# A change to a kernel

A Trainium2 kernel in Tile. Each change is traced through the code before it is run; then its result is given, and at the end why.

## The inputs

From the reference program:

~~~python
D_MODEL = 1024
BATCH = 1
SEQ = 256
DEPTH = 4
N_MIXERS = 3
D_FF = 2816
EPS = 1e-6
GDN_HEADS = 8
GDN_DK = 128
GDN_DV = 128
GDN_CONV = 4
GDN_CHUNK = 64
SC_WIDTH = 3
NSA_HEADS = 16
NSA_KV_HEADS = 4
NSA_GROUP = NSA_HEADS // NSA_KV_HEADS
NSA_DH = 64
CMP_BLOCK = 32
CMP_STRIDE = 16
CMP_HIDDEN = 256
SLC_BLOCK = 64
SLC_TOPK = 16
N_LOCAL = 2
WINDOW = 512
NSA_Q_BLOCK = 32
ROPE_THETA = 10000.0
NEG = -1e30
FORCE = 1e9
N_GDN = (DEPTH + 2) // 3
N_SC = (DEPTH + 1) // 3
N_NSA = DEPTH // 3
kernel_name = "hybrid_gdn_shortconv_nsa_macaron"
~~~

The reference program's inputs, by name, type and shape:

~~~text
x: float32 [1, 256, 1024]
positions: int32 [1, 256]
ffn_norm: float32 [4, 2, 1024]
ffn_w_gate_up: float32 [4, 2, 1024, 5632]
ffn_w_down: float32 [4, 2, 2816, 1024]
mixer_norm: float32 [4, 1024]
gdn_w_in: float32 [2, 1024, 4112]
gdn_conv_w: float32 [2, 4, 3072]
gdn_A_log: float32 [2, 8]
gdn_dt_bias: float32 [2, 8]
gdn_out_norm: float32 [2, 128]
gdn_w_out: float32 [2, 1024, 1024]
sc_w_in: float32 [1, 1024, 3072]
sc_conv_w: float32 [1, 3, 1024]
sc_w_out: float32 [1, 1024, 1024]
nsa_w_in: float32 [1, 1024, 2608]
nsa_q_norm: float32 [1, 64]
nsa_k_norm: float32 [1, 3, 64]
nsa_cmp_pe: float32 [1, 2, 32, 64]
nsa_cmp_w1: float32 [1, 2, 2048, 256]
nsa_cmp_b1: float32 [1, 2, 256]
nsa_cmp_w2: float32 [1, 2, 256, 64]
nsa_cmp_b2: float32 [1, 2, 64]
nsa_w_out: float32 [1, 1024, 1024]
~~~

## The kernel

This version passes the check below. Parts that the changes do not touch are left out, as marked.

~~~python
from contextlib import ExitStack
import concourse.bass as bass
import concourse.tile as tile
from concourse import mybir
from concourse._compat import with_exitstack
F32 = mybir.dt.float32
F32R = mybir.dt.float32r
BF16 = mybir.dt.bfloat16
I32 = mybir.dt.int32
AF = mybir.ActivationFunctionType
OP = mybir.AluOpType
AX = mybir.AxisListType
D = 1024
S = 256
DFF = 2816
KT = D // 128
FT = DFF // 128
EPS = 1e-6
ROPE_THETA = 10000.0
PI, TWO_PI = 3.1415925, 6.283185307179586
# ... lines 21 to 26 stand in the diff
        self.nc = tc.nc
        self.raw_pool = ctx.enter_context(tc.tile_pool(name="raw", bufs=self.LOADS))
        self.part_pool = ctx.enter_context(tc.tile_pool(name="parts", bufs=self.ROOM))
        self.srcs, self.halves, self.last, self.kept = [], [], {}, set()
        self.raw, self.parts = {}, {}
        self.loaded = self.high = self.low = self.retired = self.freed = 0
    def add(self, srcs, halves):
        first, piece = len(self.srcs), len(self.halves) // 2
        self.srcs += srcs
        for n, view in halves:
            self.last[first + n] = len(self.halves)
            self.halves.append((first + n, view))
        return list(range(piece, len(self.halves) // 2))
    def keep(self, srcs):
        first = len(self.srcs)
        self.srcs += srcs
        self.kept.update(range(first, len(self.srcs)))
        return list(range(first, len(self.srcs)))
    def plain(self, c):
        return self.raw[c]
    def release(self, c):
        self.kept.remove(c)
        self.last[c] = -1
        self.free()
    def free(self):
        while self.freed < self.loaded and self.freed not in self.kept and self.last[self.freed] < self.low:
# ... lines 53 to 55 left out
    def view(t, dims):
# ... lines 57 to 60 left out
        return t[:, :n].rearrange(f"p ({' '.join(names)}) -> p {' '.join(names)}", **dict(zip(names, dims)))
    def load(self):
        while self.loaded < min(self.freed + self.LOADS, len(self.srcs)):
            src = self.srcs[self.loaded]
            raw = self.view(self.raw_pool.tile([128, 2048], F32, name="raw"), src.shape[1:])
# ... lines 66 to 81 left out
        raw = self.half(g)
# ... lines 83 to 93 left out
    def ahead(self, i, engine=None):
        while self.high < min(2 * i + 2, len(self.halves), self.retired + self.ROOM):
# ... lines 96 to 100 left out
        while self.low < self.high:
# ... lines 102 to 112 left out
def kernel_body(ctx, tc, plan, a, out):
    nc = tc.nc
    ctx.enter_context(tc.manual_schedule())
    const = ctx.enter_context(tc.tile_pool(name="const", bufs=1))
    big = ctx.enter_context(tc.tile_pool(name="big", bufs=1))
    work = ctx.enter_context(tc.tile_pool(name="work", bufs=2))
    psum = ctx.enter_context(tc.tile_pool(name="psum", bufs=1, space=bass.MemoryType.PSUM))
    W = Weights(tc, ctx)
    def bank(tag="acc"):
        return psum.tile([128, 512], F32, name=tag, tag=tag, bufs=4)
    def mid():
        return bank("mid")
    def b8(dt, name, shape=(KT, S)):
        return big.tile([128, *shape], dt, name=name, tag="b8", bufs=10)
    def t2(name, shape=(2, S), dt=F32):
        return work.tile([128, *shape], dt, name=name, tag="t2", bufs=8)
    def add_pairs(w):
        w = w.rearrange("(k p) (t n) -> p k t n", p=128, t=2)
        ids = []
        for c in range(0, w.shape[3], 256):
            ids += W.add([w[:, h:h + 4, :, c:c + 256] for h in (0, 4)],
                         [(h, lambda r, s=s: r[:, :, :, s * 128:(s + 1) * 128]) for s in range(2) for h in range(2)])
        return ids
    def add_rows(w, rows):
        w = w.rearrange("(k p) n -> p k n", p=128)
        ids = []
        for c in range(0, rows // 128, 2):
            ids += W.add([w[:, c:c + 2]], [(0, lambda r, s=s: r[:, s:s + 1]) for s in range(2)])
        return ids
    def add_cols(w, c0, n):
        w = w.rearrange("(k p) n -> p k n", p=128)
        ids = []
        for c in range(c0, c0 + n, 512):
            ids += W.add([w[:, h:h + 4, c:c + 512] for h in (0, 4)],
                         [(h, lambda r, s=s: r[:, :, s * 256:(s + 1) * 256]) for s in range(2) for h in range(2)])
        return ids
    def add_wide(w, c):
        w = w.rearrange("(k p) n -> p k n", p=128)
        return W.add([w[:, h:h + 4, c:c + 512] for h in (0, 4)],
                     [(h, lambda r, s=s: r[:, 2 * s:2 * s + 2]) for h in range(2) for s in range(2)])
    steps = []
    for kind, layer, i in plan:
        if kind == "ffn":
# ... lines 156 to 164 stand in the diff
            steps.append((add_wide(w, 1536), add_wide(w, 2048), add_wide(w, 0), add_cols(w, 1024, 512),
                          add_wide(w, 512), W.keep([w1[0, 0], w1[0, 1]]), W.keep([w1[1, 0], w1[1, 1]]),
                          add_rows(a["nsa_w_out"][i], D)))
        if kind == "sc":
            w = a["sc_w_in"][i]
            steps.append((add_pairs(w[:, D:]), add_cols(w, 0, D), add_rows(a["sc_w_out"][i], D)))
    xin = b8(F32, "xin", (2, D))
    norm_rows = t2("norm_rows", (128,))[:96]
    nc.sync.dma_start(norm_rows[:64], a["ffn_norm"].rearrange("l i (k p) -> (l i k) p", p=128))
    nc.scalar.dma_start(norm_rows[64:], a["mixer_norm"].rearrange("l (k p) -> (l k) p", p=128))
    for c in range(0, D, 512):
        nc.sync.dma_start(xin[:, :, c:c + 512], a["x"][0, :, c:c + 512].rearrange("(t p) d -> p t d", p=128))
    W.load()
    ij = const.tile([128, 128], I32, name="ij")
    nc.gpsimd.iota(ij, pattern=[[1, 128]], base=0, channel_multiplier=-1)
    ident = const.tile([128, 128], F32, name="ident")
    nc.vector.tensor_scalar(ident, ij, 0.0, None, op0=OP.is_equal)
    ones = const.tile([128, 128], F32, name="ones")
    nc.vector.memset(ones, 1.0)
    neghalf = const.tile([128, 16], F32, name="neghalf")
    nc.vector.memset(neghalf, -0.5)
    def busy(times):
        p = mid()
        for _ in range(times):
            nc.tensor.matmul(p[:, :128], ones, ident, start=True, stop=True)
    x = const.tile([128, KT, S], F32, name="x")
# ... lines 191 to 197 left out
    def norm_start():
        n = Normed()
        n.hi, n.lo = b8(F32R, "xhi"), b8(F32R, "xlo")
        n.sq = b8(F32, "sq")
# ... lines 202 to 216 left out
    def norm_sums(n):
# ... lines 218 to 220 left out
        n.r = work.tile([128, 2], F32, name="rcol")
        nc.vector.tensor_scalar(n.r, p[:, :2], 1.0 / D, EPS, op0=OP.mult, op1=OP.add)
        nc.gpsimd.tensor_tensor(n.r, n.r, neghalf[:, :2], op=OP.pow)
    def norm_rows(n):
# ... lines 225 to 227 left out
        p = bank()[:, :S]
        nc.tensor.matmul(p, ones, dg, start=True, stop=True)
        W.lo()
        n.rb = work.tile([128, S], F32, name="rb")
# ... lines 232 to 238 left out
    def rest(steps):
        while True:
            try:
                next(steps)
# ... lines 243 to 253 left out
    def add_rows_steps(pieces, inputs, ktiles, scale, next_col, engine=None):
        outs = [pair("mid") for _ in range(4)]
        nn = None
        for q, j in enumerate(pieces):
            last = q == len(pieces) - 1
# ... lines 259 to 261 left out
            for kk, m in ([(kk, m) for m in range(0, KT, 2) for kk in range(2)] if last else
# ... lines 263 to 265 left out
                for s in range(2):
                    sl = slice((m + s) * 128, (m + s + 1) * 128)
                    mm3(outs[m // 2][:, s], (hi[:, sl], lo[:, sl]), inputs(k), k == 0 and s == 0, k == ktiles - 1)
                if last and kk == 1:
                    nc.vector.scalar_tensor_tensor(x[:, m:m + 2], outs[m // 2], scale, x[:, m:m + 2],
# ... lines 271 to 313 left out
    def dense(j, n):
        acc = pair()
# ... lines 316 to 320 left out
    def two_first(pieces, n):
        accs = [dense(pieces[0], n), pair()]
        W.use(pieces[1])
        for k in range(KT):
# ... lines 325 to 328 left out
            if k == 5:
                norm_rows(n)
                W.ahead(pieces[0] + 3)
            two_cols(pieces[1], accs[1], [k], n)
        W.retire(pieces[1])
        W.ahead(pieces[1] + 3)
        return accs
    def ffn(pieces, n, next_col, loads):
        gu, dn = pieces
        hh, hl = [], []
        def tail(m, acc):
# ... lines 340 to 350 left out
            if m % 8 == 0:
                hh.append(b8(F32R, "hhi"))
                hl.append(b8(F32R, "hlo"))
# ... lines 354 to 357 left out
        accs = two_first(gu, n)
        for m in range(2):
            tail(m, accs[m])
        for m in range(2, FT):
            acc = dense(gu[m], n)
# ... lines 363 to 373 left out
    def sc(pieces, n, next_col):
        cx, bs, outs = pieces
        sc_consts()
        y = b8(F32, "sc_y")
        zh, zl = b8(F32R, "sc_zh"), b8(F32R, "sc_zl")
        def tail(m, acc, rb2):
# ... lines 380 to 388 left out
            for j in (1, 2):
                w = sc_taps[:, (2 - j) * 8 + m:(2 - j) * 8 + m + 1]
                nc.vector.scalar_tensor_tensor(yc[:, j:], c[:, :S - j], w, yc[:, j:], op0=OP.mult, op1=OP.add)
            W.lo()
            nc.gpsimd.tensor_mul(y[:, m], yc, n.rb)
        accs = two_first(cx, n)
        rb2 = work.tile([128, S], F32, name="rb2", bufs=1)
        nc.vector.tensor_mul(rb2, n.rb, n.rb)
        for m in range(2):
            tail(m, accs[m], rb2)
        for m in range(2, KT):
            tail(m, dense(cx[m], n), rb2)
        for m in range(0, KT, 2):
            acc = dense(bs[m // 2], n)
# ... lines 403 to 410 left out
        return add_rows_out(outs, lambda k: (zh[:, k], zl[:, k]), KT, 1.0, next_col)
# ... lines 412 to 414 left out
    dram = ctx.enter_context(tc.tile_pool(name="dram", bufs=1, space=bass.MemoryType.DRAM))
    def small(name, shape, dt=F32):
        return work.tile([128, *shape], dt, name=name, bufs=1)
    def gdn_masks():
# ... lines 419 to 444 left out
        if not hasattr(G, "identb"):
# ... lines 446 to 450 left out
    def gdn_loads(g, i):
# ... lines 452 to 454 left out
        nc.gpsimd.dma_start(wab, a["gdn_w_in"][i, :, 4 * D:].rearrange("(k p) n -> p k n", p=128))
        g.rows = small("adt", (2, 8))
        for t, x in enumerate(("gdn_A_log", "gdn_dt_bias")):
            src = a[x][i]
            nc.gpsimd.dma_start(g.rows[:, t], bass.AP(tensor=src.tensor, offset=src.offset, ap=[[0, 128], [1, 8]]))
        g.on = small("onorm", (1,))
        nc.gpsimd.dma_start(g.on, a["gdn_out_norm"][i].rearrange("(p o) -> p o", o=1))
        yield
        if not hasattr(G, "tri"):
# ... lines 464 to 472 left out
    def gdn_decays(g, n):
        p = mid()[:16, :S]
        for k in range(KT):
            mm3(p, [v[:, k] for v in g.ab], (n.hi[:, k], n.lo[:, k]), k == 0, k == KT - 1)
        c = t2("abrows", (S,))[:16]
# ... lines 478 to 498 left out
        s, s2, q = small("gs", (2, 8)), small("gs2", (2, 8)), small("gq", (2, 8))
# ... lines 500 to 527 left out
    def tiles(j, n, engine=None, other=None):
        acc = pair()
        W.use(j)
        for k in range(KT):
            if k:
                yield
            two_cols(j, acc, [k], n)
            converted(k, engine, other)
        W.retire(j)
        return [acc]
    class Dense:
        def __init__(self, work):
            self.tails, self.done = [], 0
            self.steps, self.finished = self.run(work), False
        def run(self, work):
            for products, tail in work:
                acc = yield from products
                self.tails.append(tail(acc))
                yield
            self.finished = True
        def pump(self):
            self.tails = [t for t in self.tails if next(t, self) is not self]
        def fill(self, steps):
            for _ in range(steps):
                next(self.steps, None)
                self.done += 1
                self.pump()
        def until(self, step):
            self.fill(max(0, step - self.done))
        def meet(self, condition):
            while not condition():
                self.fill(1)
        def products(self):
            for _ in self.steps:
                self.done += 1
                self.pump()
    def l2(name, shape=(2, S), dt=F32):
        return work.tile([128, *shape], dt, name=name, tag="l2", bufs=5)
    def wait(steps):
        for _ in range(steps):
# ... lines 568 to 573 stand in the diff
    LK = 20
    LQ = 4
    LV = 12
    LM = 7
    LS = 8
    LT = 5
    LP = 2
    LE = 0
    LF = 5
    C1 = 2
    C2 = 6
    C3 = 1
    def conv(t, taps, tiles, o):
        for s, m in enumerate(tiles):
            nc.scalar.activation(o[:, s], t[:, s], AF.Copy, scale=taps[:, 72 + m:73 + m])
        yield from wait(C1)
        for s, m in enumerate(tiles):
            for j in (1, 2, 3):
                c = (3 - j) * 24 + m
                nc.vector.scalar_tensor_tensor(o[:, s, j:], t[:, s, :S - j], taps[:, c:c + 1], o[:, s, j:],
                                               op0=OP.mult, op1=OP.add)
        yield from wait(C2)
# ... lines 596 to 602 stand in the diff
        iv, ivt = b8(F32, "giv", (16, 128)), b8(F32, "givt", (16, 128))
        for half in range(2):
            h = Gdn()
            h.keys = h.roots = h.values = 0
            h.ga = b8(F32, "ga", (4, 2, 2, 128))
            k = b8(F32, "gk", (4, 4, 128))
            h.k2 = k[:, :2]
            h.kd, h.kE, h.qd = (k[:, q] for q in range(3))
            h.iv, h.ivt = iv[:, 8 * half:8 * half + 8], ivt[:, 8 * half:8 * half + 8]
            h.K, h.sv = [None, None], sv[:, half]
            h.gates = [k[:, 3]]
            H.append(h)
        def scaled(acc):
            while not hasattr(n, "rb"):
                yield
            t = t2("g_t")
            nc.vector.tensor_mul(t, acc, n.rb[:, None, :].to_broadcast([128, 2, S]))
            yield
            return t
        def two_heads():
            return mid().rearrange("p (x t c) -> p x t c", x=2, t=2)
        def turned(x):
            p = two_heads()
            for e in range(2):
                for t in range(2):
                    nc.tensor.transpose(p[:, e, t], x[:, e, t * 128:(t + 1) * 128], ident)
            return p
        def products(k, x):
            p = two_heads()
            for e in range(2):
                for t in range(2):
                    c = slice(t * 128, (t + 1) * 128)
# ... lines 635 to 641 left out
        def decayed(p):
# ... lines 643 to 657 left out
            done.add(("decays", p))
            yield
        def keys_in(p, acc):
# ... lines 661 to 664 left out
            while "steps" not in done:
                yield
            yield from conv(t, g.taps, (8 + 2 * p, 9 + 2 * p), k)
            nc.scalar.activation(t, k, AF.Tanh, scale=0.5)
            yield from wait(C3)
            nc.vector.scalar_tensor_tensor(k, t, 1.0, k, op0=OP.add, op1=OP.mult)
            yield from wait(LT)
            while ("decays", p) not in done:
                yield
            pk = turned(k)
            pa = products(k, k)
            yield from wait(LP)
            nc.vector.tensor_mul(f.ga[:, e:e + 2, :, 1], pa, f.ga[:, e:e + 2, :, 0])
            squares(pk, q, e, 1)
            nc.scalar.activation(f.k2[:, :, e:e + 2], pk.rearrange("p x t c -> p t x c"), AF.Copy)
            m = n2[:, q, e:e + 2].rearrange("p h t -> p (h t)")
            nc.vector.tensor_scalar(m, ss[:, q, e:e + 2, :, 1].rearrange("p h t -> p (h t)"), 4 * EPS, None, op0=OP.add)
            f.keys += 2
            yield from wait(LS)
            nc.gpsimd.tensor_tensor(f.sv[:, 2 * e:2 * e + 4], m, G.half[:, :4], op=OP.pow)
            f.roots += 2
            yield from wait(LK)
            for x in range(2):
                h = 2 * p + x
                nc.scalar.activation(f.kd[:, e + x], f.kd[:, e + x], AF.Copy, scale=g.ekd[:, h:h + 1])
                nc.scalar.activation(f.kE[:, e + x], f.kE[:, e + x], AF.Copy, scale=g.egc[:, h:h + 1])
        def queries_in(p, acc):
# ... lines 692 to 698 stand in the diff
            while ("decays", 3) not in done:
                yield
            nc.scalar.activation(o, o, AF.Silu)
            yield from wait(LQ)
            pk = turned(o)
            pa = products(f.K[p % 2], o)
            nc.gpsimd.tensor_mul(f.qd[:, e:e + 2], o[:, :, 128:], f.qd[:, e:e + 2])
            yield
# ... lines 707 to 715 stand in the diff
                yield
# ... lines 717 to 726 stand in the diff
                    c = 2 * (e + x) + t
                    nc.scalar.activation(f.v[:, c], pv[:, x, t], AF.Copy, scale=f.sv[:, c:c + 1])
# ... lines 729 to 736 stand in the diff
                yield
            done.add(("gates", q))
        def lanes():
            db = dram.tile([4, 16, 32, 32], F32, name="db", bufs=2)
            di = dram.tile([4, 16, 32, 32], F32, name="di", bufs=2)
            d, nD = small("gD", (2, 4, 2)), small("gnD", (2, 8))
            for q in range(2):
                h = H[q]
                while h.keys < 4:
                    yield
                nc.vector.reciprocal(d[:, q], n2[:, q])
                nc.vector.tensor_mul(d[:, q], d[:, q], g.beta[:, :, 4 * q:4 * q + 4].rearrange("p t h -> p h t"))
                h.D = d[:, q].rearrange("p h t -> p (h t)")
                nc.vector.tensor_scalar(nD[:, q], h.D, -1.0, None, op0=OP.mult)
                h.B = h.ga.rearrange("p h t s c -> p (h t) s c")[:, :, 1]
                nc.vector.tensor_mul(h.B, h.B, nD[:, q, :, None].to_broadcast([128, 8, 128]))
                yield from wait(2)
                for b in range(4):
                    r = slice(32 * b, 32 * b + 32)
                    nc.scalar.dma_start(db[b, 8 * q:8 * q + 8].rearrange("m e c -> e m c"), h.B[r, :, r])
                if q == 0:
                    yield
            V, T = (H[1].ivt[:, 4 * x:4 * x + 4].rearrange("p x (y c) -> p (x y) c", c=32) for x in range(2))
            nc.gpsimd.iota(T.bitcast(I32), pattern=[[-2, 16], [1, 32]], base=0, channel_multiplier=0)
            nc.vector.tensor_copy(V, T.bitcast(I32))
            nc.vector.tensor_scalar(V, V, G.odd[:, :1], None, op0=OP.is_equal)
            yield from wait(4)
# ... lines 764 to 771 stand in the diff
            for k in range(31):
                e, c = k // 2 + 1, 31 - k
                if e == 1:
                    nc.vector.scalar_tensor_tensor(V[:, 0, k + 1:], M[:, k, k + 1:], V[:, 0, k:k + 1],
                                                   V[:, 0, k + 1:], op0=OP.mult, op1=OP.add)
                    continue
                t = T[:, :e * c].rearrange("p (e c) -> p e c", c=c)
                nc.vector.tensor_mul(t, M[:, k:k + 1, k + 1:].to_broadcast([128, e, c]),
                                     V[:, :e, k:k + 1].to_broadcast([128, e, c]))
                nc.vector.tensor_add(V[:, :e, k + 1:], V[:, :e, k + 1:], t)
                yield
            done.add("lanes")
            yield
            for r in range(2):
                nc.scalar.dma_start(di.rearrange("b m (i r) c -> (b m) r i c", r=2)[:, r], V[64 * r:64 * r + 64])
            yield from wait(4)
            for b in range(4):
                r = slice(32 * b, 32 * b + 32)
                nc.scalar.dma_start(iv[r, :, r], di[b].rearrange("m e c -> e m c"))
            yield from wait(5)
            done.add("inverses")
        def merges(q, tag):
            h = H[q]
            iv, ivt = ([v[:, 4 * x:4 * x + 4] for x in range(2)] for v in (h.iv, h.ivt))
            B = [h.B[:, 4 * x:4 * x + 4] for x in range(2)]
            for x in range(2):
                p = four(tag)
                for y in range(4):
                    nc.tensor.transpose(p[:, y], iv[x][:, y], ident)
                nc.scalar.activation(ivt[x], p, AF.Copy)
            yield
            for n in (32, 64):
                r = 128 if n == 32 else 64
                mask = (G.m1 if n == 32 else G.m2).rearrange("p (a b c) -> p a b c", b=2, c=n)[:, None, :, 0]
                blocks = [[v.rearrange("p y (a b c) -> p y a b c", b=2, c=n)[:, :, :, z] for v in vs]
                          for z, vs in enumerate((ivt, iv))]
                def narrow():
                    p = bank(tag)[:, :256].rearrange("p (y c) -> p y c", y=4)
                    return p, p.rearrange("p y (a c) -> p y a c", c=n)
                pt = []
                for x in range(2):
                    p, pn = narrow()
                    for y in range(4):
                        nc.tensor.matmul(p[:, y], B[x][:, y], blocks[0][x][:, y], start=True, stop=True)
                    t = t2("g_pt", (4, r))
                    if n == 32:
                        nc.vector.memset(t, 0.0)
# ... lines 819 to 822 left out
                    pt.append((t, tn))
                yield
                for x in range(2):
# ... lines 826 to 828 left out
                    if n == 32:
                        p2, p2n = narrow()
                        for y in range(4):
                            nc.tensor.matmul(p2[:, y], iv[x][:, y], pt[x][1][:, y], start=True, stop=True)
# ... lines 833 to 835 left out
        def scan(q, tag):
            h = H[q]
            D = h.D.rearrange("p (e t) -> p e t", t=2)
            v = h.v.rearrange("p (e t) c -> p e t c", t=2)
            iv, wT = h.iv, h.ivt[:, :4]
# ... lines 841 to 845 left out
            p = every(lambda e, o: nc.tensor.matmul(o, iv[:, 2 * e], v[:, e, 0], start=True, stop=True))
            nc.vector.tensor_mul(v[:, :, 0], p, D[:, :, 0, None].to_broadcast([128, 4, 128]))
            p = every(lambda e, o: nc.tensor.matmul(o, h.kE[:, e], iv[:, 2 * e + 1], start=True, stop=True))
# ... lines 849 to 851 left out
            nc.scalar.activation(h.S, p, AF.Copy)
            h.o = [every(lambda e, o: nc.tensor.matmul(o, h.ga[:, e, 0, 0], v[:, e, 0], start=True, stop=True))]
            yield
            def new(e, o):
                nc.tensor.matmul(o, iv[:, 2 * e + 1], v[:, e, 1], start=True, stop=False)
                nc.tensor.matmul(o, wT[:, e], h.S[:, e], start=False, stop=True)
            p = every(new)
            nc.vector.tensor_mul(v[:, :, 1], p, D[:, :, 1, None].to_broadcast([128, 4, 128]))
            yield
            def out(e, o):
                nc.tensor.matmul(o, h.qd[:, e], h.S[:, e], start=True, stop=False)
                nc.tensor.matmul(o, h.ga[:, e, 1, 0], v[:, e, 1], start=False, stop=True)
            h.o.append(every(out))
            yield
        z = []
        def finish(q, t, tag):
            h = H[q]
            junk = t2("g_osq", (128,))
            rf = small(f"g_rf{t}", (4,))
            for e in range(4):
                nc.scalar.activation(junk, h.o[t][:, e], AF.Square, accum_out=rf[:, e:e + 1])
            o = t2("g_o", (4, 128))
            nc.vector.tensor_mul(o, h.o[t], h.gates[t])
            nc.vector.scalar_tensor_tensor(rf, rf, 1.0 / 128, cq[:, q, :, t], op0=OP.mult, op1=OP.add)
            nc.gpsimd.tensor_tensor(rf, rf, neghalf[:, :4], op=OP.pow)
            yield
            nc.vector.tensor_mul(o, o, rf[:, :, None].to_broadcast([128, 4, 128]))
            yield
            p = four(tag)
            for e in range(4):
                nc.tensor.transpose(p[:, e], o[:, e], ident)
            c = slice(t * 128, (t + 1) * 128)
            if not z:
                z.extend((b8(F32R, "gzh"), b8(F32R, "gzl")))
            zh, zl = (y[:, 4 * q:4 * q + 4, c] for y in z)
# ... lines 887 to 896 stand in the diff
        next(decays)
        norm_rows(n)
        def decay_steps():
            yield from wait(2)
            next(decays)
            yield
            next(decays)
            done.add("steps")
            yield from wait(LD)
            next(decays)
            for p in range(4):
                yield from wait(LE)
                for _ in decayed(p):
                    yield from wait(LF)
        dense.tails.append(decay_steps())
        dense.tails.append(lanes())
        dense.meet(lambda: "inverses" in done)
        both = [merges(q, "mid") for q in range(2)]
        for _ in both[0]:
            next(both[1], None)
            dense.fill(F1)
        dense.meet(lambda: {("queries", 0), ("queries", 1), ("gates", 0)} <= done and H[0].values == 2)
        def outputs(q, tag):
            nc.vector.tensor_scalar(cq[:, q], ss[:, q, :, :, 0], 128 * EPS, 128 * EPS * EPS, op0=OP.mult, op1=OP.add)
            s, f = scan(q, tag), [finish(q, t, tag) for t in range(2)]
# ... lines 922 to 926 left out
        for _ in range(F2):
            next(first)
            dense.fill(F3)
        dense.products()
        dense.meet(lambda: not dense.tails)
        rows = add_rows_steps(outs, lambda k: (z[0][:, k], z[1][:, k]), KT, 1.0, next_col)
# ... lines 933 to 940 left out
    def rows_of(dst, src):
        nc.gpsimd.dma_start(dst, bass.AP(tensor=src.tensor, offset=src.offset, ap=[[0, 128], [1, dst.shape[1]]]))
    def nsa_loads(g, i):
# ... lines 944 to 968 left out
        if not hasattr(G, "identb"):
# ... lines 970 to 1000 left out
        c = b8(F32, "nsa_c", (1792,))
        g.rope = c[:, :768].rearrange("p (q x t d) -> p q x t d", q=3, x=2, t=2)
        g.vc = c[:, 768:1792].rearrange("p (g x d) -> p g x d", g=4, x=4)
        for q, w in ((0, 0), (1, 2), (2, 3)):
            for h in range(2):
                own, other = (g.rows[:, w, None, 32 * x:32 * x + 32].to_broadcast([128, 2, 32]) for x in (h, 1 - h))
                f = slice(32 * h, 32 * h + 32)
# ... lines 1008 to 1012 left out
    def wide(js, n, engine=None):
        accs = [bank(), bank()]
        for q, j in enumerate(js):
            W.use(j)
            for kk in range(4):
                k = 4 * q + kk
                wh, wl = W.part(j, kk)
                for t in range(2):
                    if k or t:
                        yield
                    xh, xl = (v[:, k, t * 128:(t + 1) * 128] for v in (n.hi, n.lo))
                    nc.tensor.matmul(accs[t], xh, wh, start=k == 0, stop=False)
                    nc.tensor.matmul(accs[t], xh, wl, start=False, stop=False)
                    nc.tensor.matmul(accs[t], xl, wh, start=False, stop=k == KT - 1)
                    converted(2 * kk + t, engine)
            W.retire(j)
        return accs
    def nsa(pieces, n, next_col, g):
        sel, win, q0, cc, q1, w1k, w1v, outs = pieces
# ... lines 1032 to 1037 left out
        gates = small("ngates", (2, 16, 3))
        r2 = small("nr2", (2,))
        def gate_products():
            p = bank()[:48, :S]
# ... lines 1042 to 1046 left out
        def gates_in(acc):
            c = t2("gate_rows", (S,))[:48]
            nc.scalar.activation(c, acc, AF.Copy)
            rh = small("nrh", (2,))
            nc.vector.tensor_scalar(rh, n.r, 0.5, None, op0=OP.mult)
            yield from wait(2)
            p = mid()[:, :96].rearrange("p (t c) -> p t c", t=2)
            for t in range(2):
                nc.tensor.transpose(p[:, t], c[:, t * 128:(t + 1) * 128], ident[:48, :48])
            yield
            for t in range(2):
                nc.scalar.activation(gates[:, t], p[:, t].rearrange("p (h x) -> p h x", x=3), AF.Tanh,
                                     scale=rh[:, t:t + 1])
            yield
            nc.vector.tensor_scalar(gates, gates, 0.5, 0.5, op0=OP.mult, op1=OP.add)
            ready.add("gates")
        kv2 = b8(F32, "kv2", (2, 4, S))
        blk = [l2("blk", (8, 4, 15)) for _ in range(2)]
        def cc_in(s, acc):
            while not hasattr(n, "rb"):
                yield
            ev = t2("ev")
            nc.vector.tensor_mul(ev, acc, n.rb[:, None, :].to_broadcast([128, 2, S]))
            yield from wait(2)
            nc.gpsimd.dma_start(kv2[:64, s, 1::2], ev[64:])
            nc.gpsimd.dma_start(kv2[64:, s, 0::2, :S - 1], ev[:64, :, 1:])
            nc.scalar.activation(kv2[:64, s, 0::2], ev[:64], AF.Copy)
            nc.scalar.activation(kv2[64:, s, 1::2, :S - 1], ev[64:, :, 1:], AF.Copy)
            yield from wait(14 if s == 0 else 8)
            while s and "blk" not in ready:
# ... lines 1077 to 1084 left out
        def compress(s, ws):
            while ("blk", s) not in ready:
# ... lines 1087 to 1102 left out
        def compressed(s, ph):
# ... lines 1104 to 1116 left out
            if s == 0:
# ... lines 1118 to 1139 left out
                for x in range(2):
                    r = slice(64 * x, 64 * x + 64)
                    nc.vector.tensor_copy(kc2[r, :, x, :15], p[r, :60].rearrange("p (g c) -> p g c", c=15))
            else:
# ... lines 1144 to 1155 left out
                for x in range(4):
                    r = slice(32 * x, 32 * x + 32)
# ... lines 1158 to 1161 left out
        kv = b8(F32, "kv", (2, 2, 512))
        kr = small("nkr", (2, 2, 4))
        kT = [b8(F32R, x, (2, 4, S)) for x in ("kTh", "kTl")]
        def root(r, t, scale):
            nc.vector.tensor_scalar(r, r, r2[:, t:t + 1], EPS, op0=OP.mult, op1=OP.add)
            flat = r if len(r.shape) == 2 else r.rearrange("p a b -> p (a b)")
            nc.gpsimd.tensor_tensor(flat, flat, neghalf[:, :flat.shape[1]], op=OP.pow)
            yield from wait(3)
            nc.vector.tensor_scalar(r, r, n.r[:, t:t + 1], scale, op0=OP.mult, op1=OP.mult)
        def rotate(src, cos, sin, shape):
# ... lines 1172 to 1174 left out
            for h in range(2):
                f, o = slice(32 * h, 32 * h + 32), slice(32 - 32 * h, 64 - 32 * h)
# ... lines 1177 to 1180 left out
        def branch_in(br, accs):
            for t in range(2):
                nc.scalar.activation(kv[:, t, br, :256], accs[t][:, :256], AF.Copy)
                nc.scalar.activation(kv[:, t, br, 256:], accs[t][:, 256:], AF.Copy, scale=n.r[:, t:t + 1])
                sq = t2("ksq", (4, 64))
                nc.scalar.activation(sq, accs[t][:, :256].rearrange("p (g d) -> p g d", d=64), AF.Square)
# ... lines 1187 to 1189 left out
            while br == 0:
# ... lines 1191 to 1193 left out
            for t in range(2):
                yield from root(kr[:, t], t, 1.0)
                x = kv[:, t, :, :256].rearrange("p b (g d) -> p b g d", d=64)
# ... lines 1197 to 1199 left out
                for b in range(2):
# ... lines 1201 to 1208 left out
                    c = slice(t * 128, (t + 1) * 128)
# ... lines 1210 to 1214 left out
        def queries_in(b, accs):
            f = Q[b] = Gdn()
            f.qr = b8(F32R, "qr", (8, S))
            qs = b8(F32, "qs", (2048,))
            f.qs = qs[:, :1024].rearrange("p (g t) -> p g t", t=S)
            f.pc = qs[:, 1024:1536].rearrange("p (t g c) -> p t g c", t=2, g=2)
            for t in range(2):
                c = slice(t * 128, (t + 1) * 128)
                x = accs[t].rearrange("p (h d) -> p h d", d=64)
                sq = t2("qsq", (8, 64))
                nc.scalar.activation(sq, x, AF.Square)
                yield
                r = work.tile([128, 8], F32, name="nqr")
                nc.vector.tensor_reduce(r, sq, axis=AX.X, op=OP.add)
                yield from root(r, t, 0.125)
                q = t2("qs", (8, 64))
                nc.vector.tensor_mul(q, x, r[:, :, None].to_broadcast([128, 8, 64]))
                y, sn = rotate(q, g.rope[:, 0, 0, t, None, :], g.rope[:, 0, 1, t, None, :], [128, 8, 64])
                yield from wait(2)
                p = four()
                for h in range(4):
                    nc.tensor.transpose(p[:, h], q[:, 2 * h:2 * h + 2], ident)
                yield
                nc.scalar.activation(f.qs[:, :, c], p, AF.Copy)
                nc.vector.tensor_add(y, y, sn)
                yield from wait(0)
                d = [t2("qd", (4, 2, 64), F32R) for _ in range(2)]
                ym = [y[:, 4 * m:4 * m + 4] for m in range(2)]
                for m in range(2):
                    nc.scalar.activation(d[m][:, :, 0], ym[m], AF.Copy)
                yield from wait(0)
                for m in range(2):
                    nc.gpsimd.tensor_sub(d[m][:, :, 1], ym[m], d[m][:, :, 0])
                yield from wait(3)
                for m in range(2):
                    p = four()
                    for h in range(4):
                        nc.tensor.transpose(p[:, h], d[m][:, h].bitcast(F32), ident)
                    yield
                    nc.scalar.activation(f.qr[:, 4 * m:4 * m + 4, c], p, AF.Copy)
            ready.add(("queries", b))
            while ("compressed", 0) not in ready:
                yield
            yield from wait(0)
            yield from compressed_weights(b)
            ready.add(("pc", b))
        def compressed_weights(b):
            f = Q[b]
            p = mid()[:, :256].rearrange("p (t h c) -> p t h c", t=2, c=16)
            for t in range(2):
                for i in range(4):
                    nc.tensor.matmul(p[:, t, 2 * i:2 * i + 2], f.qs[:, i, t * 128:(t + 1) * 128],
# ... lines 1267 to 1271 left out
            m = work.tile([128, 2, 8], F32, name="ncm")
# ... lines 1273 to 1281 left out
            for t in range(2):
                nc.vector.scalar_tensor_tensor(m[:, t], gates[:, t, 8 * b:8 * b + 8, 0], g.any[:, t:t + 1], m[:, t],
# ... lines 1284 to 1292 left out
        def cc_item(s):
            return tiles(cc[s], n), lambda acc: cc_in(s, acc[0])
        dense = Dense([(wide(sel, n), lambda accs: branch_in(0, accs)),
                       (wide(win, n, nc.gpsimd), lambda accs: branch_in(1, accs)),
                       (wide(q0, n, nc.gpsimd), lambda accs: queries_in(0, accs)),
                       (gate_products(), gates_in), cc_item(0), cc_item(1),
                       (wide(q1, n), lambda accs: queries_in(1, accs)),
                       (compress(0, w1k), lambda ph: compressed(0, ph)),
                       (compress(1, w1v), lambda ph: compressed(1, ph))])
        dense.fill(10)
        norm_sums(n)
        dense.fill(2)
        norm_rows(n)
        nc.vector.scalar_tensor_tensor(r2, n.r, 1.0 / 64, n.r, op0=OP.mult, op1=OP.mult)
        dense.meet(lambda: ("queries", 0) in ready and ("kr", 1) in ready and "gates" in ready and dense.done >= 80)
        z = []
        items = [(h, t, x) for h in range(4) for t in range(2) for x in range(4)]
# ... lines 1310 to 1312 left out
        def scores(h, t, x):
# ... lines 1314 to 1320 left out
            nm, sm = work.tile([128, 2], F32, name="nnm", bufs=4), work.tile([128, 2], F32, name="nsm", bufs=4)
# ... lines 1322 to 1328 left out
            nc.vector.tensor_mul(sm, sm, gates[:, t, 4 * h + x, 1:])
# ... lines 1330 to 1342 left out
        def values(h, t, x):
            if (t, x) == (0, 0):
                PO[h] = pair()
                nc.tensor.matmul(PO[h], G.identb, zero[:, :1, None].to_broadcast([128, 2, S]), start=True, stop=False,
                                 skip_group_check=True)
            c = slice(t * 128, (t + 1) * 128)
            o = PO[h][64 * (x % 2):64 * (x % 2) + 64, x // 2, c]
            pt = PT.pop((h, t, x))
            for b in range(2):
                for k in range(t + 1):
                    nc.tensor.matmul(o, kv[:, k, b, 256 + 64 * h:320 + 64 * h], pt[:, b, k], start=False,
                                     stop=False, skip_group_check=True)
        def head_out(h):
# ... lines 1356 to 1359 left out
            if not z:
                z.extend((b8(F32R, "nzh"), b8(F32R, "nzl")))
            hs = slice(2 * h, 2 * h + 2)
            nc.scalar.activation(z[0][:, hs], PO[h], AF.Copy)
            nc.vector.tensor_sub(z[1][:, hs], PO[h], z[0][:, hs])
        rows = add_rows_steps(outs, lambda k: (z[0][:, k], z[1][:, k]), KT, 1.0, next_col, nc.gpsimd)
        taken, done = 0, 0
        running = []
        for q in range(len(items) + 3):
            if q == 16:
                dense.meet(lambda: ("queries", 1) in ready)
            for part in "stcv":
                if part == "s" and q < len(items):
                    running.append(scores(*items[q]))
                    next(running[-1])
                if part == "c" and 1 <= q <= len(items):
                    next(running.pop(0), None)
                if part == "t" and 2 <= q < len(items) + 2:
                    turned(*items[q - 2])
                if part == "v" and 3 <= q:
                    values(*items[q - 3])
            while 8 * done + 10 <= q and ("pc", done // 2) in ready and ("compressed", 1) in ready:
                head_out(done)
                done += 1
# ... lines 1384 to 1386 left out
            if dense.tails or not dense.finished:
                dense.fill(3)
                for _ in range(0):
                    dense.pump()
            if tag == "mid" and dense.finished and ("queries", 1) in ready:
                tag, switched = "acc", q
            if tag == "acc" and q >= switched + 3:
                for _ in range(1):
                    if taken < 8 * done:
# ... lines 1396 to 1399 left out
    for kind, layer, i in plan:
        cols.append((layer * 2 + i) * 8 if kind == "ffn" else 64 + layer * 8)
    cols.append(None)
# ... lines 1403 to 1432 left out
    for q, (kind, layer, i) in enumerate(plan):
        if kind == "ffn":
            then = (plan[q + 1:q + 2] or plan[:1])[0]
            n = ffn(steps[q], n, cols[q + 1], loads_of(then[0], then[2]))
        if kind == "gdn":
            n = gdn(steps[q], n, cols[q + 1], g)
        if kind == "nsa":
            n = nsa(steps[q], n, cols[q + 1], g)
        if kind == "sc":
            n = sc(steps[q], n, cols[q + 1])
# ... lines 1443 to 1446 left out
_INS = ["x", "positions", "ffn_norm", "ffn_w_gate_up", "ffn_w_down", "mixer_norm",
        "gdn_w_in", "gdn_conv_w", "gdn_A_log", "gdn_dt_bias", "gdn_out_norm", "gdn_w_out",
# ... lines 1449 to 1452 left out
def build(inputs, plan=PLAN):
# ... lines 1454 to 1464 left out
    outs = [nc.dram_tensor(f"out_{i}_dram", shape, _mybir.dt.from_np(_np.dtype(dtype)),
                           kind="ExternalOutput").ap() for i, (shape, dtype) in enumerate(_OUTS)]
    with _tile.TileContext(nc) as tc:
        kernel_body(tc, plan, args, outs[0])
# ... lines 1469 to 1474 left out
~~~

## The check

Each version is built for the chip and then run in the instruction-level simulator with its race detector on. The run must end, and the outputs must be finite and agree with the reference within bounds. A version can fail by a data race, a semaphore race, a deadlock, NaN or inf, wrong values, a read of memory that it has not written, or a refusal by the build. The simulator fills memory that was never written with NaN and refuses most reads of bytes that still belong to an earlier tile. Tile gives a tile its slot at its first write; tiles of one tag take their slots in the order in which the code first writes them, while other ready work may be reordered; a deadlock over slots is found when the kernel is built.

## Change 1, to the kernel above

~~~diff
--- before.py
+++ after.py
@@ -21,6 +21,7 @@
 TWO_PI_PARTS = (6.28125, 0.0019350051879882812, 3.0199159819e-07)
 ROUND = 12582912.0
 GELU = 0.7978845608028654
+GDN_ORDER = "k0 g0 k1 g1 v0 v1 q0 q1".split()
 class Weights:
     ROOM, LOADS = 6, 4
     def __init__(self, tc, ctx):
@@ -156,9 +157,11 @@
             steps.append((add_pairs(a["ffn_w_gate_up"][layer, i]), add_rows(a["ffn_w_down"][layer, i], DFF)))
         if kind == "gdn":
             w = a["gdn_w_in"][i]
-            kv = [add_cols(w, d + c, 512) for c in (0, 512) for d in (D, 2 * D)]
-            steps.append((kv, [add_wide(w, 3 * D + c) for c in (0, 512)], add_cols(w, 0, D),
-                          add_rows(a["gdn_w_out"][i], D)))
+            units = {}
+            for u in GDN_ORDER:
+                c = D * "qkvg".index(u[0]) + 512 * int(u[1])
+                units[u] = (add_wide if u[0] == "g" else add_cols)(w, *([c] if u[0] == "g" else [c, 512]))
+            steps.append((units, add_rows(a["gdn_w_out"][i], D)))
         if kind == "nsa":
             w = a["nsa_w_in"][i]
             w1 = a["nsa_cmp_w1"][i].rearrange("s (h m p) n -> s h p m n", h=2, p=128)
@@ -568,6 +571,8 @@
             yield
     LD = 10
     F1 = 2
+    QW = 1
+    VW = 1
     F2 = 3
     F3 = 3
     F4 = 3
@@ -596,7 +601,7 @@
     def four(tag="mid"):
         return bank(tag).rearrange("p (x c) -> p x c", x=4)
     def gdn(pieces, n, next_col, g):
-        kv, gs, qs, outs = pieces
+        units, outs = pieces
         ss = small("ss", (2, 4, 2, 2))
         cq, n2, sv = small("gcq", (2, 4, 2)), small("n2", (2, 4, 2)), small("gsv", (2, 8))
         done, H = set(), []
@@ -692,7 +697,7 @@
             q, e = p // 2, 2 * (p % 2)
             f = H[q]
             t = yield from scaled(acc)
-            while "lanes" not in done:
+            while QW and "lanes" not in done:
                 yield
             o = t2("g_q")
             yield from conv(t, g.taps, (2 * p, 2 * p + 1), o)
@@ -707,9 +712,16 @@
             squares(pk, q, e, 0)
             nc.vector.tensor_mul(f.ga[:, e:e + 2, :, 0], pa, f.ga[:, e:e + 2, :, 0])
             done.add(("queries", p))
+        def room(h):
+            if not hasattr(h, "v"):
+                w = b8(F32, "gv", (16, 128))
+                h.v, h.S = w[:, :8], w[:, 8:12]
+                h.gates.append(w[:, 12:])
         def values_in(p, acc):
             f, e = H[p // 2], 2 * (p % 2)
             t = yield from scaled(acc)
+            while VW and "lanes" not in done:
+                yield
             o = t2("g_vc")
             yield from conv(t, g.taps, (16 + 2 * p, 17 + 2 * p), o)
             while ("decays", 3) not in done or f.roots < e + 2:
@@ -717,10 +729,7 @@
             nc.scalar.activation(o, o, AF.Silu)
             yield from wait(LV)
             pv = turned(o)
-            if not hasattr(f, "v"):
-                w = b8(F32, "gv", (16, 128))
-                f.v, f.S = w[:, :8], w[:, 8:12]
-                f.gates.append(w[:, 12:])
+            room(f)
             yield
             for x in range(2):
                 for t in range(2):
@@ -729,8 +738,9 @@
             f.values += 1
         def gates_in(q, accs):
             h = H[q]
-            while ("decays", 3) not in done or not hasattr(h, "v"):
-                yield
+            while ("decays", 3) not in done:
+                yield
+            room(h)
             for t in range(2):
                 nc.scalar.activation(h.gates[t], accs[t].rearrange("p (e c) -> p e c", e=4), AF.Silu,
                                      scale=n.r[:, t:t + 1])
@@ -764,8 +774,8 @@
             M = H[0].ivt
             nc.gpsimd.memset(iv, 0.0)
             flat = db.rearrange("b m e c -> (b m) (e c)")
-            nc.scalar.dma_start(M.rearrange("p x c -> p (x c)"),
-                                bass.AP(tensor=flat.tensor, offset=flat.offset, ap=[[0, 2], [1024, 64], [1, 1024]]))
+            for r in range(2):
+                nc.scalar.dma_start(M[64 * r:64 * r + 64].rearrange("p x c -> p (x c)"), flat)
             yield from wait(LM)
             M = M.rearrange("p x (y c) -> p (x y) c", c=32)
             T = T.rearrange("p e c -> p (e c)")
@@ -887,10 +897,15 @@
             nc.scalar.activation(zh, p, AF.Copy, scale=g.on)
             nc.vector.scalar_tensor_tensor(zl, p, g.on, zh, op0=OP.mult, op1=OP.subtract)
             yield
-        dense = Dense([(tiles(kv[2 * q + x][e], n), lambda acc, p=2 * q + e, f=f: f(p, acc[0]))
-                       for q in range(2) for x, f in enumerate((keys_in, values_in)) for e in range(2)]
-                      + [(wide(gs[q], n), lambda accs, q=q: gates_in(q, accs)) for q in range(2)]
-                      + [(tiles(qs[p], n), lambda acc, p=p: queries_in(p, acc[0])) for p in range(4)])
+        work = []
+        for u, ids in units.items():
+            q = int(u[1])
+            if u[0] == "g":
+                work.append((wide(ids, n), lambda accs, q=q: gates_in(q, accs)))
+            else:
+                f = dict(q=queries_in, k=keys_in, v=values_in)[u[0]]
+                work += [(tiles(ids[e], n), lambda acc, p=2 * q + e, f=f: f(p, acc[0])) for e in range(2)]
+        dense = Dense(work)
         dense.fill(9)
         norm_sums(n)
         decays = gdn_decays(g, n)
~~~

### Trace

1. Hunks in order.
 - `GDN_ORDER` fixes the weight order k0 g0 k1 g1 v0 v1 q0 q1.
 - `steps` now holds a dict `units` of piece ids plus the output rows.
 - `QW = 1`, `VW = 1` are new flags.
 - `gdn` unpacks `units, outs`.
 - `queries_in` waits for "lanes" under `QW`, as before.
 - `room(h)` makes tile `gv` (tag b8) for v, S and the second gate block.
 - `values_in` gains a wait for "lanes" while it holds `t` (tag t2, 8 slots).
 - `values_in` and `gates_in` both call `room`; `gates_in` no longer waits for `h.v`.
 - The load of `M` from `db` becomes two DMAs of 64 partitions.
 - The `Dense` work list follows `units`.

2. Piece ids. `add_cols(w, c, 512)` adds four halves, so two ids, and `ids[e]` for e = 0, 1 fits. `add_wide` adds four halves, two ids, used as `js` in `wide`. Offsets are q 0, k 1024, v 2048, g 3072, plus 512 for unit 1, as the removed lines had. Weights are registered and consumed in the same dict order. This place is sound.

3. The `M` load. `flat` is [64, 1024]; `M[64 * r:64 * r + 64]` flattened is [64, 8·128] = [64, 1024]. The old pattern `[[0, 2], [1024, 64], [1, 1024]]` put the same 64 rows on both halves. All 128 partitions are written before the loop reads `M`, through tiles that Tile tracks. Closed by the shapes.

4. `room`. Who names `h.gates[1]` before its first read? `gates_in` calls `room(h)` before `for t in range(2)`, and `values_in` calls `room(f)` before writing `f.v`. `hasattr` makes the tile once. The b8 tiles are xhi, xlo, giv, givt, two ga, two gk and two gv, ten of ten slots, and both gv were also made before the queries' products ended in the old order. No new peak shows.

5. Acc banks. `wide` for g0 leaves two of four acc banks held until `("decays", 3)`, and g1 takes the other two. The number of yields in `decayed` is left out, so whether v0 meets a full tag is not settled here.

6. Timing of the tails, in `dense` steps. A `tiles` product takes 8 steps, a `wide` product 16. So k0 ends at 16, g0 at 32, k1 at 48, g1 at 64, v tiles at 72, 80, 88, 96, q tiles at 104, 112, 120, 128. Key tile p = 3 arrives at 48; one yield, C1 = 2, C2 = 6, C3 = 1, LT = 5 and LP = 2 give its `f.keys += 2` at about 65, later if the decays are late.
 `lanes` passes its key wait near 66, waits 2, 4 and LM = 7, then yields 30 times in the k loop. "lanes" is therefore set near 109 or later. All four value tails have arrived by 96.

7. Tag t2 at step 109. Each value tail is parked at `while VW and "lanes" not in done`, holding its `g_t`, which conv still has to read: four slots. Query p = 0 is parked likewise with one more. When "lanes" is set, one pump makes `o = t2("g_vc")` four times and `g_q` once: ten live tiles against `bufs=8`. The fourth `g_vc` must wait on the Scalar engine for a `g_t` to be released by Vector's `scalar_tensor_tensor`, two steps later. Does that close a cycle? With three `g_vc` placed, the first value tail's Vector operations have their inputs, so a release is possible unless an intervening Vector weight conversion needs later Scalar work. `converted` is left out, so this alone is not proven.
 If "lanes" comes after step 128, all eight slots hold parked `g_t`. The first `g_vc` then has no slot, and every `g_t` is released only by reading an `o` not yet written: a plain cycle.

8. Tag t2 at the merges. After "lanes" the inverse steps are one yield, `wait(4)`, `wait(5)`, so "inverses" is set at lanes + 10, about 119. `dense.meet` then stops, both `merges` run to their first yield, `dense.fill(F1)` runs 2 steps, to 121, and each merge makes two `t2("g_pt", (4, r))`, first written by `nc.vector.memset(t, 0.0)`. Four slots are needed.
 - Value tails: `g_vc` is written at 109, conv ends at 117 with Silu, then `wait(LV)` with LV = 12 puts `pv = turned(o)` at 129. Four slots are held at 121.
 - Query p = 0: written at 109, conv 8 steps, LQ = 4, last read emitted at 121; it can become free.
 - Query p = 1: `o` written at 113, last read at 125. One slot.
 - Query p = 2: `t` at 120, `o` at 121, `t` last read at 123. Two slots.
 Seven are held, so one slot is free for four `g_pt`.

9. What could release a slot for the second `g_pt`? The memset stands at the head of Vector's queue, which `tc.manual_schedule()` keeps in the order written.
 - Query p = 2's `t` is released by conv's `scalar_tensor_tensor` at 123, behind the memset on Vector.
 - Query p = 1's `o` needs `turned(o)` on the Tensor engine at 125.
 - The value `g_vc` need `turned(o)` at 129.
 On the Tensor engine, the merge's next stage at 123 issues `nc.tensor.matmul(p2[:, y], iv[x][:, y], pt[x][1][:, y], ...)`, which reads the `g_pt` not yet written. `tc.manual_schedule()` keeps the Tensor engine's order too, so the transposes of 125 and 129 stand behind it. Vector waits for Tensor, Tensor waits for Vector. The cycle is closed.

10. Does it depend on exact steps? The value tiles' hold runs from lanes to lanes + 20, and the four `g_pt` come at lanes + 12, so four and four fill the tag by themselves. Any query tail whose tile is still live exceeds it, and queries p = 1 and 2 arrive in that span. A later "lanes" only parks more queries, up to the case in step 7. In the old code the value tails had no such wait; they ran well before the merges, leaving queries and `g_pt` alone to share eight slots.

11. Weighing. Indices, shapes and the DMA split hold. The added `VW` wait bunches four value tails onto t2 together with the queries and the merges, and the tag runs out with its releases behind the waiting instructions. Slot exhaustion with the releases behind the waiting instructions is a build-time deadlock, so it would be met before any value is computed. A deadlock is the forecast; the remaining doubt is the left-out yields in `decayed` and the conversion lines.

Verdict before the run: it deadlocks (chance of passing: 14 in 100).

### Result

The version deadlocked.

~~~text
DeadlockException: Deadlock detected!
Tile raw_3934 (needed by I-3935, InstDMACopy from kernel.py::71) is waiting for a slot of tag 'raw' (without tag= or offset=, a tile's tag is its name) of pool 'raw' (bufs=4); all of that tag's slots are held by raw_3398, raw_3546, raw_3593, raw_3696.
Tile g_pt_3739 (needed by I-3740, InstMemset from kernel.py::828) is waiting for a slot of tag 't2' of pool 'work' (bufs=8); all of that tag's slots are held by g_pt_3723, g_pt_3731, g_q_3614, g_t_3716, g_vc_3524, g_vc_3527, g_vc_3530, g_vc_3533.
Tile mid_3776 (needed by I-3777, InstMatmult from kernel.py::838) is waiting for a slot of tag 'mid' (without tag= or offset=, a tile's tag is its name) of pool 'psum' (bufs=4); all of that tag's slots are held by mid_3705, mid_3710, mid_3734, mid_3742.
If the tiles on a line above must be live at the same time, raise bufs= for their tag or give some of them another tag.
  line 1487, in kernel: nc, arrays = build(inputs)
  line 1482, in build: with _tile.TileContext(nc) as tc:
~~~

## Trying a fix

Steps 8 and 9 found this fault. `g_pt_3739` is refused in `t2` while two `g_pt`, four `g_vc`, `g_q_3614` and `g_t_3716` hold its eight slots; the raw and `mid` lines name other waiting tiles. The merges must start after both halves' value tails have released `g_vc`.

~~~diff
--- before.py
+++ after.py
@@ -926,5 +926,5 @@
         dense.tails.append(decay_steps())
         dense.tails.append(lanes())
-        dense.meet(lambda: "inverses" in done)
+        dense.meet(lambda: "inverses" in done and all(h.values == 2 for h in H))
         both = [merges(q, "mid") for q in range(2)]
         for _ in both[0]:
~~~

Values finish about 21 steps after "lanes", independently of the merges, so all four `g_vc` have their last reads issued before any `g_pt` is written. Up to about three query tiles then share eight slots with four `g_pt`. The new order and `VW` wait stay. The remaining risks are four `pv` tiles filling `mid` beside a query's transposes, and shifted query tails meeting the second group of `g_pt` or `finish`. Both look smaller than the closed cycle. Chance of passing: 77 in 100.

The patched version passed the check.

The run confirms that the merges, started after the value tails, find their slots; the patched version was not run on a chip. The patch cures the fault and gives up the overlap of the value tails with the merges. "must start after both halves' value tails have released" is too strong: two more free slots would serve those four `g_pt`. `VW = 0` is another place to mend; it takes back the added wait, and it was not run.

## Why change 1 failed

A tile's slot comes back only after its last access, and the engine queues here keep program order; a tag whose readers stand behind the instruction that waits for a slot never frees one. That is the code's `bufs=8` with step 9's queue order.

The Tensor link differs from step 9's. The message has that engine at I-3777, a matmul (likely the merges' next stage, in left-out lines), for want of a mid slot. mid_3734 and mid_3742 are likely merge products whose copies come after the refused memset. mid_3705 and mid_3710 are likely query 0's `pk` and `pa`, with `pa` read by a Vector `tensor_mul` behind it. The transposes that would free `g_vc` stand behind I-3777. The raw line is likely a consequence.

Before the change the value tails did not wait for "lanes", and `k0 v0 k1 v1` brought them in earlier. The run bears out the slot count; the mid links are read from the code.

On a chip. The build stops while the instructions are being ordered, so no program exists and nothing reaches a chip.

The trace in hindsight. The deadlock forecast was right; step 8 with step 10 decided it: values held 20 steps, merges at 12.
Step 6, "yields 30 times": `e == 1` holds for k = 0 and 1, so 29.
Step 8, "Seven are held, so one slot is free": the list shows no `g_q` of the newest query, so six were held and two were free.
Step 9, "the second `g_pt`": the third. Its Tensor block named the `p2` matmul reading `g_pt`; the message shows a matmul waiting for a mid slot, which the trace did not count.
Step 5 and step 7's doubt rested on left-out lines; the message names no acc tile, all four `g_vc` were placed, and the patched version passed with the same weight order and `VW = 1`.

To carry over. When a change adds a wait to tails that hold slots of a shared tag, count what they hold when the wait opens together with the next consumer of that tag, and check whether the releasing instructions stand behind that consumer on its queue.
